# A change to a kernel

A Trainium2 kernel in Tile. Each change is traced through the code before it is run; then its result is given, and at the end why.

## The inputs

From the reference program:

~~~python
D_MODEL = 2048
BATCH = 1
SEQ = 512
DEPTH = 1
DEC_BATCH = 8
DEC_SEQ = 1
PAST_LEN = 4096
PAGE_SIZE = 128
MIX_WIDTH = D_MODEL
DN_WIDTH = MIX_WIDTH // 2
DN_HEADS = 8
DN_HEAD_DIM = DN_WIDTH // DN_HEADS
CONV_W = 4
CHUNK = 64
POOL_WIDTH = MIX_WIDTH - DN_WIDTH
POOL_WINDOWS = (2, 4, 8, 16)
N_POOL_GROUPS = len(POOL_WINDOWS)
POOL_GROUP = POOL_WIDTH // N_POOL_GROUPS
POOL_BUF = max(POOL_WINDOWS) - 1
D_FF = -(-8 * D_MODEL // (3 * 256)) * 256
IN_COLS = 4 * DN_WIDTH + 2 * DN_HEADS + POOL_WIDTH
EPS = 1e-6
kernel_name = "hymba_gdn_pool_decoder_step"
_drawn_inputs = setup_inputs
def setup_inputs(seed: int = 0) -> dict:
    key = jax.random.key(seed)
    ks = jax.random.split(key, 20)
    f32 = jnp.float32
    def nrm(k, shape, scale):
        return jax.random.normal(k, shape, f32) * scale
    x_prompt = nrm(ks[0], (BATCH, SEQ, D_MODEL), 1.0)
    x_sample = nrm(ks[1], (DEC_BATCH, DEC_SEQ, D_MODEL), 1.0)
    state_delta = nrm(ks[2], (DEPTH, DEC_BATCH, DN_HEADS, DN_HEAD_DIM, DN_HEAD_DIM), DN_HEAD_DIM ** -0.5)
    state_conv = nrm(ks[3], (DEPTH, DEC_BATCH, CONV_W - 1, 3 * DN_WIDTH), 1.0)
    state_pool = nrm(ks[4], (DEPTH, DEC_BATCH, POOL_BUF, POOL_WIDTH), 1.0)
    norm_mix = 1.0 + nrm(ks[5], (DEPTH, D_MODEL), 0.02)
    w_in = nrm(ks[6], (DEPTH, D_MODEL, IN_COLS), D_MODEL ** -0.5)
    conv_w = nrm(ks[7], (DEPTH, CONV_W, 3 * DN_WIDTH), CONV_W ** -0.5)
    a_log = jnp.log(jax.random.uniform(ks[8], (DEPTH, DN_HEADS), f32, 1.0, 16.0))
    dt = jnp.exp(jax.random.uniform(ks[9], (DEPTH, DN_HEADS), f32, math.log(1e-3), math.log(1e-1)))
    dt_bias = dt + jnp.log(-jnp.expm1(-dt))
    dn_norm = 1.0 + nrm(ks[10], (DEPTH, DN_HEAD_DIM), 0.02)
    w_pool = nrm(ks[11], (DEPTH, N_POOL_GROUPS, POOL_GROUP, POOL_GROUP), POOL_GROUP ** -0.5)
    pool_scale = 1.0 + nrm(ks[12], (DEPTH, POOL_WIDTH), 0.1)
    w_out = nrm(ks[13], (DEPTH, MIX_WIDTH, D_MODEL), (2 * DEPTH * MIX_WIDTH) ** -0.5)
    norm_ffn = 1.0 + nrm(ks[14], (DEPTH, D_MODEL), 0.02)
    w_gate_up = nrm(ks[15], (DEPTH, D_MODEL, 2 * D_FF), D_MODEL ** -0.5)
    w_down = nrm(ks[16], (DEPTH, D_FF, D_MODEL), (2 * DEPTH * D_FF) ** -0.5)
    norm_final = 1.0 + nrm(ks[17], (D_MODEL,), 0.02)
    return {"x_prompt": x_prompt, "x_sample": x_sample,
            "state_delta": state_delta, "state_conv": state_conv, "state_pool": state_pool,
            "norm_mix": norm_mix, "w_in": w_in, "conv_w": conv_w, "a_log": a_log,
            "dt_bias": dt_bias, "dn_norm": dn_norm, "w_pool": w_pool, "pool_scale": pool_scale,
            "w_out": w_out, "norm_ffn": norm_ffn, "w_gate_up": w_gate_up, "w_down": w_down,
            "norm_final": norm_final}
def setup_inputs(seed=0):
    import zlib
    import numpy as np
    out = dict(_drawn_inputs(seed))
    spreads = {}
    factors = {'dn_norm': 8.0, 'norm_ffn': 5.457, 'norm_final': 2.816}
    for name, (base, spread) in spreads.items():
        noise = np.random.default_rng([zlib.crc32(name.encode()), seed]).standard_normal(out[name].shape)
        drawn = base * np.exp(spread * noise) if base else spread * noise
        out[name] = __import__('jax').numpy.asarray(drawn.astype(out[name].dtype))
    for name, factor in factors.items():
        out[name] = (out[name] * factor).astype(out[name].dtype)
    return out
~~~

## The kernel

This version passes the check below. Parts that the changes do not touch are left out, as marked.

~~~python
from contextlib import ExitStack
import concourse.bass as bass
import concourse.tile as tile
from concourse import mybir
from concourse._compat import with_exitstack
from concourse.masks import make_identity
F32 = mybir.dt.float32
F32R = mybir.dt.float32r
I32 = mybir.dt.int32
AF = mybir.ActivationFunctionType
ALU = mybir.AluOpType
AX = mybir.AxisListType
PSUM = bass.MemoryType.PSUM
DRAM = bass.MemoryType.DRAM
P = 128
D = 2048
KT = D // P
NB = 8
SEQ = 512
NTOK = NB + SEQ
H = 8
NCH = 4
FF = 5632
FT = FF // P
EPS = 1e-6
POOLBUF = 15
CHUNKS = ((0, 264), (264, 520))
GROUPS = (11, 11, 11, 11)
HG = 8
BUFS = {
# ... lines 31 to 33 left out
SKEW = 3
AHEAD = 2000
@with_exitstack
def decoder_kernel(ctx, tc, x_prompt, x_sample, state_delta, state_conv, state_pool, norm_mix, w_in,
                   conv_w, a_log, dt_bias, dn_norm, w_pool, pool_scale, w_out, norm_ffn, w_gate_up,
                   w_down, norm_final, y_prompt, y_sample, nd_prompt, nc_prompt, np_prompt,
                   nd_sample, nc_sample, np_sample):
    nc = tc.nc
    te, act, dve, pool, sp = nc.tensor, nc.scalar, nc.vector, nc.gpsimd, nc.sync
    const = ctx.enter_context(tc.tile_pool(name="const", bufs=1))
    dram = ctx.enter_context(tc.tile_pool(name="dram", bufs=1, space=DRAM))
    ps_mm = ctx.enter_context(tc.tile_pool(name="ps_mm", bufs=3, space=PSUM))
    ps_dn = ctx.enter_context(tc.tile_pool(name="ps_dn", bufs=5, space=PSUM))
    wpl = ctx.enter_context(tc.tile_pool(name="wpl", bufs=3))
    big = ctx.enter_context(tc.tile_pool(name="big", bufs=1))
    def pst():
        return ps_dn.tile([P, 512], F32, tag="dn", name="dn")
    ident = const.tile([P, P], F32, name="ident")
    make_identity(nc, ident)
    ones = const.tile([P, P], F32, name="ones")
    pool.memset(ones, 1.0)
    triu = const.tile([P, P], F32, name="triu")
    pool.affine_select(out=triu, in_=ones, compare_op=ALU.is_ge, fill=0.0, base=0,
                       pattern=[[1, P]], channel_multiplier=-1)
    stril = const.tile([P, P], F32, name="stril")
    pool.affine_select(out=stril, in_=ones, compare_op=ALU.is_gt, fill=0.0, base=0,
                       pattern=[[-1, P]], channel_multiplier=1)
    mneg = const.tile([P, P], F32, name="mneg")
# ... lines 62 to 64 left out
    striu = const.tile([P, P], F32, name="striu")
    pool.affine_select(out=striu, in_=ones, compare_op=ALU.is_gt, fill=0.0, base=0,
                       pattern=[[1, P]], channel_multiplier=-1)
    i32 = const.tile([P, 32], F32, name="i32")
    s32 = const.tile([P, 32], F32, name="s32")
    for q in range(4):
        r = slice(32 * q, 32 * q + 32)
        pool.tensor_copy(i32[r, :], ident[r, r])
        pool.tensor_copy(s32[r, :], striu[r, r])
    mhalf = const.tile([P, 8], F32, name="mhalf")
    pool.memset(mhalf, -0.5)
    epst = const.tile([P, 1], F32, name="epst")
    pool.memset(epst, EPS)
    xh = big.tile([P, KT, NTOK], F32R, name="xh")
    xl = big.tile([P, KT, NTOK], F32R, name="xl")
    mixa = big.tile([P, 8, NTOK], F32, name="mixa")
    mixb = big.tile([P, 8, NTOK], F32, name="mixb")
    mix = [mixa[:, k, :] for k in range(8)] + [mixb[:, k, :] for k in range(8)]
    xhk = [xh[:, k, :] for k in range(KT)]
    xlk = [xl[:, k, :] for k in range(KT)]
    xs_d = dram.tile([KT, P, NTOK], F32, name="xs_d")
    def granule(view, k0, n, mcols):
        raw = wpl.tile([P, HG * P], F32, tag="raw", name="raw")
        hi = wpl.tile([P, HG * P], F32R, tag="hi", name="hi")
        lo = wpl.tile([P, HG * P], F32R, tag="lo", name="lo")
        f = n * mcols
        with tc.high_priority(offset=AHEAD):
            sp.dma_start(raw[:, :f].rearrange("p (k c) -> p k c", k=n), view[:, k0:k0 + n, :])
            act.copy(hi[:, :f], raw[:, :f])
            dve.tensor_tensor(lo[:, :f], raw[:, :f], hi[:, :f].bitcast(F32), op=ALU.subtract)
        return (hi[:, :f].rearrange("p (k c) -> p k c", k=n),
                lo[:, :f].rearrange("p (k c) -> p k c", k=n))
    def weights(view, K):
        ng = -(-K // HG)
        sizes = [K // ng + (1 if i < K % ng else 0) for i in range(ng)]
        out = []
        k0 = 0
        for n in sizes:
            hi, lo = granule(view, k0, n, P)
            for j in range(n):
                out.append((hi[:, j, :], lo[:, j, :]))
            k0 += n
        return out
    def product(w, hi, lo, evict, korder=None):
        K = len(w)
        ks = list(range(K)) if korder is None else korder
        acc = [ps_mm.tile([P, c1 - c0], F32, tag="mm", name="mm") for c0, c1 in CHUNKS]
        def step(ci, i):
            c0, c1 = CHUNKS[ci]
            k = ks[i]
            wh, wl = w[k]
            te.matmul(acc[ci], wh, hi[k][:, c0:c1], start=(i == 0), stop=False)
            te.matmul(acc[ci], wh, lo[k][:, c0:c1], start=False, stop=False)
            te.matmul(acc[ci], wl, hi[k][:, c0:c1], start=False, stop=(i == K - 1))
            if i == K - 1:
                with tc.high_priority(offset=AHEAD):
                    evict(ci, c0, c1, acc[ci])
        for i in range(K + SKEW):
            if i < K:
                step(0, i)
            if i >= SKEW:
                step(1, i - SKEW)
    def split(hi, lo, src):
        act.copy(hi, src)
        dve.tensor_tensor(lo, src, hi.bitcast(F32), op=ALU.subtract)
    def pow_mhalf(out, src):
        n = src.shape[0]
        pool.tensor_tensor(out, src, mhalf[:n, :src.shape[1]], op=ALU.pow)
    def rsqrt_wide(r, v, t):
        act.activation(t, v, AF.Sqrt)
        dve.reciprocal(r, t)
        dve.tensor_tensor(t, v, r, op=ALU.mult)
        dve.tensor_tensor(t, t, r, op=ALU.mult)
        dve.tensor_scalar(t, t, -0.5, 1.5, op0=ALU.mult, op1=ALU.add)
        dve.tensor_tensor(r, r, t, op=ALU.mult)
    def win_view(c0):
        return w_in[0].rearrange("(k p) c -> p k c", p=P)[:, :, c0:c0 + P]
    prm = const.tile([P, 160], F32, name="prm")
    with tc.tile_pool(name="ph0", bufs=2) as ph0:
        xts = []
        for ti in range(5):
            xt = ph0.tile([NB if ti == 0 else P, D], F32, name="xt", bufs=5)
            src = x_sample.rearrange("b s d -> (b s) d") if ti == 0 else x_prompt[0][P * (ti - 1):P * ti, :]
            sp.dma_start(xt, src)
            xts.append(xt)
        pr1 = ph0.tile([P, P], F32, name="pr1", bufs=1)
        pr2 = ph0.tile([32, P], F32, name="pr2", bufs=1)
        sp.dma_start(pr1[0:96, :], conv_w[0].rearrange("i (t p) -> (i t) p", p=P))
        sp.dma_start(pr1[96:112, :], norm_mix[0].rearrange("(t p) -> t p", p=P))
        sp.dma_start(pr1[112:128, :], norm_ffn[0].rearrange("(t p) -> t p", p=P))
        sp.dma_start(pr2[0:16, :], norm_final.rearrange("(t p) -> t p", p=P))
        sp.dma_start(pr2[16:24, :], pool_scale[0].rearrange("(t p) -> t p", p=P))
        sp.dma_start(pr2[24:25, :], dn_norm[0:1, :])
        ptp = pst()
        te.transpose(ptp[:, 0:128], pr1, ident)
        te.transpose(ptp[:, 128:153], pr2[:25, :], ident[:25, :25])
        dve.tensor_copy(prm[:, 0:153], ptp[:, 0:153])
        def cw(i, t):
            return prm[:, i * 24 + t:i * 24 + t + 1]
        def nmix(k):
            return prm[:, 96 + k:97 + k]
        def nffn(k):
            return prm[:, 112 + k:113 + k]
        def nfin(k):
            return prm[:, 128 + k:129 + k]
        def pscale(k):
            return prm[:, 144 + k:145 + k]
        dnw = prm[:, 152:153]
        ss0 = ph0.tile([P, 8], F32, name="ss0", bufs=1)
        rs0 = ph0.tile([P, 8], F32, name="rs0", bufs=1)
        rb = ph0.tile([P, NTOK], F32, name="rb", bufs=1)
        for ti in range(5):
            n, c0 = (NB, 0) if ti == 0 else (P, NB + P * (ti - 1))
            cs = slice(c0, c0 + n)
            xt = xts[ti]
            sq = ph0.tile([P, D], F32, name="sq", bufs=1)
            act.activation(sq[:n, :], xt[:n, :], AF.Square, accum_out=ss0[:n, ti:ti + 1])
            dve.tensor_scalar(ss0[:n, ti:ti + 1], ss0[:n, ti:ti + 1], 1.0 / D, EPS, op0=ALU.mult, op1=ALU.add)
            pow_mhalf(rs0[:n, ti:ti + 1], ss0[:n, ti:ti + 1])
            dg = ph0.tile([P, P], F32, name="dg")
            dve.tensor_scalar(dg[:n, :n], ident[:n, :n], rs0[:n, ti:ti + 1], None, op0=ALU.mult)
            pb = pst()
            te.matmul(pb[:, :n], ones[:n, :], dg[:n, :n], start=True, stop=True)
            dve.tensor_copy(rb[:, cs], pb[:, :n])
            for kg in range(4):
                pt = pst()
                ptv = pt[:, :4 * n].rearrange("p (k c) -> p k c", k=4)
                for kk in range(4):
                    k = 4 * kg + kk
                    te.transpose(ptv[:, kk, :], xt[:n, k * P:(k + 1) * P], ident[:n, :n])
                stg = ph0.tile([P, 512], F32, name="stg")
                sv = stg[:, :4 * n].rearrange("p (k c) -> p k c", k=4)
                act.copy(sv, ptv)
                sp.dma_start(xs_d[4 * kg:4 * kg + 4, :, cs].rearrange("k p c -> p k c"), sv)
                xm = ph0.tile([P, 512], F32, name="xm")
                xv = xm[:, :4 * n].rearrange("p (k c) -> p k c", k=4)
                for kk in range(4):
                    dve.scalar_tensor_tensor(xv[:, kk, :], ptv[:, kk, :], nmix(4 * kg + kk), rb[:, cs],
                                             op0=ALU.mult, op1=ALU.mult)
                hv = xh[:, 4 * kg:4 * kg + 4, cs]
                act.copy(hv, xv)
                (pool if kg % 2 else dve).tensor_tensor(xl[:, 4 * kg:4 * kg + 4, cs], xv, hv.bitcast(F32),
                                                        op=ALU.subtract)
    HB = H * NB
    u_d = dram.tile([HB, P], F32, name="u_d")
    kns = const.tile([P, H, NB], F32, name="kns")
    sgb = const.tile([P, 2, H, NB], F32, name="sgb")
    with ExitStack() as p1:
        gt = p1.enter_context(tc.tile_pool(name="gt", bufs=1))
        d1 = p1.enter_context(tc.tile_pool(name="d1", bufs=1))
        def d1tile(tag, shape, name, dtype=F32):
            return d1.tile(shape, dtype, tag=tag, name=name, bufs=BUFS[tag])
        def scratch(*tags):
            width = {"nb": 1024, "u": 1024}
            tiles = [[d1tile(t, [P, width.get(t, SEQ)], "sc_" + t), 0] for t in tags]
            def take(n):
                for x in tiles:
                    if x[1] + n <= x[0].shape[1]:
                        x[1] += n
                        return x[0][:, x[1] - n:x[1]]
                raise ValueError(n)
            return take
        gcs = gt.tile([P, NCH, H], F32, name="gcs")
        negc = gt.tile([P, NCH, H], F32, name="negc")
        edec = gt.tile([P, NCH, H], F32, name="edec")
        egl = gt.tile([P, NCH, H], F32, name="egl")
        btok = gt.tile([P, 5, H], F32, name="btok")
        gcr_d = dram.tile([H, SEQ], F32, name="gcr_d")
        def gates():
            take = scratch("aq", "g3")
            wba_raw = d1tile("s0", [P, KT, 16], "wba_raw")
            sp.dma_start(wba_raw, w_in[0].rearrange("(k p) c -> p k c", p=P)[:, :, 4096:4112])
            wba = d1tile("kd", [P, KT, 32], "wba", F32R)
            split(wba[:, :, 0:16], wba[:, :, 16:32], wba_raw)
            bas = d1tile("s0", [32, NTOK], "bas")
            for c0, c1 in CHUNKS:
                pa = ps_mm.tile([P, c1 - c0], F32, tag="mm", name="mm")
                for k in range(KT):
                    te.matmul(pa[:32, :], wba[:, k, :], xh[:, k, c0:c1], start=(k == 0), stop=False)
                    te.matmul(pa[:32, :], wba[:, k, :], xl[:, k, c0:c1], start=False, stop=(k == KT - 1))
                dve.tensor_copy(bas[:, c0:c1], pa[:32, :])
            pt = pst()
            for c in range(NCH):
                te.transpose(pt[:, 32 * c:32 * c + 32], bas[:, NB + P * c:NB + P * (c + 1)], ident[:32, :32])
            pt2 = pst()
            te.transpose(pt2[:NB, 0:32], bas[:, 0:NB], ident[:32, :32])
            bt2 = take(160).rearrange("p (c j) -> p c j", c=5)
            dve.memset(bt2[:, 4, :], 0.0)
            dve.tensor_copy(bt2[:, 0:4, :], pt[:, 0:128].rearrange("p (c j) -> p c j", c=4))
            dve.tensor_copy(bt2[:NB, 4, :], pt2[:NB, 0:32])
            bt = take(80).rearrange("p (c j) -> p c j", c=5)
# ... lines 256 to 260 left out
            eb = take(5 * H).rearrange("p (c h) -> p c h", c=5)
            dve.tensor_scalar(eb, bt[:, :, 0:8], -80.0, None, op0=ALU.max)
            act.activation(eb, eb, AF.Exp, scale=-1.0)
            dve.tensor_scalar(eb, eb, 1.0, None, op0=ALU.add)
# ... lines 265 to 315 left out
        scv = gt.tile([P, 24, NB], F32, name="scv")
        spv = gt.tile([P, NB, 8], F32, name="spv")
        ccs = gt.tile([P, NB, 24], F32, name="ccs")
        ccp = gt.tile([P, 3, 24], F32, name="ccp")
        pcs = gt.tile([P, NB, 8], F32, name="pcs")
        pcp = gt.tile([P, POOLBUF, 8], F32, name="pcp")
        kqs = gt.tile([P, H, NB, 2], F32, name="kqs")
        vsm = gt.tile([P, H, NB], F32, name="vsm")
        rcnt = gt.tile([P, 4, 16], F32, name="rcnt")
        def states():
            take = scratch("u", "nb")
            sct = take(576).rearrange("p (b i t) -> p b i t", b=NB, i=3)
            scf = sct.rearrange("p b i t -> p (b i t)")
            rows = state_conv[0].rearrange("b i (t p) -> (b i t) p", p=P)
            for j in range(5):
                n = min(P, 576 - P * j)
                nt = d1tile("R", [P, P], "nt")
                sp.dma_start(nt[:n, :], rows[P * j:P * j + n, :])
                pt = pst()
                te.transpose(pt[:, :n], nt[:n, :], ident[:n, :n])
                dve.tensor_copy(scf[:, P * j:P * j + n], pt[:, :n])
            tm = take(192).rearrange("p (t b) -> p t b", t=24)
            for i in range(3):
                wv = prm[:, i * 24:(i + 1) * 24].rearrange("p (t o) -> p t o", o=1).broadcast_to([P, 24, NB])
                sv = sct[:, :, i, :].rearrange("p b t -> p t b")
                if i == 0:
                    pool.tensor_tensor(scv, sv, wv, op=ALU.mult)
                else:
                    pool.tensor_tensor(tm, sv, wv, op=ALU.mult)
                    pool.tensor_tensor(scv, scv, tm, op=ALU.add)
            spt = take(960).rearrange("p (b j t) -> p b j t", b=NB, j=POOLBUF)
            spf = spt.rearrange("p b j t -> p (b j t)")
            rows = state_pool[0].rearrange("b j (t p) -> (b j t) p", p=P)
            for j in range(8):
                n = min(P, 960 - P * j)
                nt = d1tile("R", [P, P], "nt")
                sp.dma_start(nt[:n, :], rows[P * j:P * j + n, :])
                pt = pst()
                te.transpose(pt[:, :n], nt[:n, :], ident[:n, :n])
                dve.tensor_copy(spf[:, P * j:P * j + n], pt[:, :n])
            for gi in range(4):
                win = 2 << gi
                for t in (2 * gi, 2 * gi + 1):
                    dve.tensor_reduce(spv[:, :, t:t + 1],
                                      spt[:, :, 16 - win:15, t].rearrange("p b (j o) -> p b o j", o=1),
                                      axis=AX.X, op=ALU.add)
            it = d1tile("ys", [P, 16], "it", I32)
            pool.iota(it, pattern=[[1, 16]], base=1, channel_multiplier=0)
            itf = take(16)
            dve.tensor_copy(itf, it)
            dve.reciprocal(itf, itf)
            for gi in range(4):
                dve.tensor_scalar(rcnt[:, gi, :], itf, float(2 << gi), None, op0=ALU.mult)
            sp.dma_start(nc_sample[0, :, 0:2, :], state_conv[0, :, 1:3, :])
            sp.dma_start(np_sample[0, :, 0:14, :], state_pool[0, :, 1:15, :])
        utfs = []
        for i in range(2):
            ut = gt.tile([P, 2, NCH, P], F32, name=f"utf{i}")
            pool.memset(ut, 0.0)
            utfs.append(ut)
        sck = gt.tile([P, H, 3, NCH], F32, name="sck")
        nd_d = dram.tile([H, 4, NCH, 32, 32], F32, name="nd_d")
        ud_d = dram.tile([H, 4, 2, NCH, 32, 32], F32, name="ud_d")
        def v3(a):
            return a.rearrange("p (c j) -> p c j", c=NCH)
        def bc3(a):
            return a.rearrange("p (c o) -> p c o", o=1).broadcast_to([P, NCH, P])
        def ck(c):
            return slice(P * c, P * (c + 1))
        def qkv_tile(sec, h, out, between=None):
            t = sec * 8 + h
            w = weights(win_view(sec * 1024 + h * P), KT)
            ext = d1tile("ext", [P, 3 + SEQ], "ext")
            pool.memset(ext[:, 0:3], 0.0)
            def evict(ci, c0, c1, acc):
                if ci == 0:
                    act.copy(ext[:, 3:3 + 256], acc[:, NB:264])
                    dve.tensor_copy(ccs[:, :, t], acc[:, 0:NB])
                else:
                    act.copy(ext[:, 3 + 256:3 + 512], acc)
            product(w, xhk, xlk, evict)
            if between is not None:
                between()
            y = d1tile("y", [P, SEQ], "y")
            dve.tensor_scalar(y, ext[:, 0:SEQ], cw(0, t), None, op0=ALU.mult)
            for i in range(1, 4):
                dve.scalar_tensor_tensor(y, ext[:, i:i + SEQ], cw(i, t), y, op0=ALU.mult, op1=ALU.add)
            act.activation(out, y, AF.Silu)
            pool.tensor_copy(ccp[:, :, t], ext[:, SEQ:SEQ + 3])
            ys = d1tile("ys", [P, NB], "ys")
            dve.scalar_tensor_tensor(ys, ccs[:, :, t], cw(3, t), scv[:, t, :], op0=ALU.mult, op1=ALU.add)
            dst = vsm[:, h, :] if sec == 2 else kqs[:, h, :, 1 - sec]
            act.activation(dst, ys, AF.Silu)
        def decay(h):
            gcb = d1tile("g3", [P, SEQ], "gcb")
            sp.dma_start(gcb, gcr_d[h:h + 1, :].broadcast_to([P, SEQ]))
            dm = d1tile("g3", [P, SEQ], "dm")
            for c in range(NCH):
                dve.scalar_tensor_tensor(dm[:, ck(c)], gcb[:, ck(c)], gcs[:, c, h:h + 1], mneg,
                                         op0=ALU.subtract, op1=ALU.min)
            act.activation(dm, dm, AF.Exp)
            return gcb, dm
        def squares(src, ss):
            junk = d1tile("junk", [P, P], "junk")
            for c in range(NCH):
                act.activation(junk, src[:, ck(c)], AF.Square, accum_out=ss[:, c:c + 1])
        def keys(h, kT, nn, kd):
            _, dm = decay(h)
            ktp = pst()
            for c in range(NCH):
                te.transpose(ktp[:, ck(c)], kT[:, ck(c)], ident)
            ss = d1tile("ss", [P, NCH], "ss")
            squares(ktp, ss)
            dve.tensor_scalar(ss, ss, EPS, None, op0=ALU.add)
            rr = d1tile("rr", [P, NCH], "rr")
            pow_mhalf(rr, ss)
            fk, ik, ad = sck[:, h, 0, :], sck[:, h, 1, :], sck[:, h, 2, :]
            dve.tensor_tensor(fk, rr, rr, op=ALU.mult)
            dve.tensor_tensor(fk, fk, btok[:, 0:4, h], op=ALU.mult)
            dve.tensor_tensor(ik, ss, rr, op=ALU.mult)
            dve.tensor_tensor(ad, fk, edec[:, :, h], op=ALU.mult)
            gp_ = pst()
            for c in range(NCH):
                te.matmul(gp_[:, ck(c)], kT[:, ck(c)], kT[:, ck(c)], start=True, stop=True)
            for c in range(NCH):
                dve.scalar_tensor_tensor(nn[:, ck(c)], gp_[:, ck(c)], fk[:, c:c + 1], dm[:, ck(c)],
                                         op0=ALU.mult, op1=ALU.mult)
            dve.tensor_tensor(v3(kd), v3(ktp), bc3(ad), op=ALU.mult)
            nn3 = v3(nn)
            for q in range(4):
                r = slice(32 * q, 32 * q + 32)
                sp.dma_start(nd_d[h, q].rearrange("c s j -> s c j"), nn3[r, :, r])
            for q in range(4):
                r = slice(32 * q, 32 * q + 32)
                pool.memset(nn3[r, :, r], 0.0)
        def eliminate(b):
            hs = slice(4 * b, 4 * b + 4)
            nb = d1tile("nb", [64, 32, 32], "nb")
            sp.dma_start(nb.rearrange("p s j -> p (s j)"), nd_d[hs].rearrange("h q c s j -> (h q c) (s j)"))
            u = d1tile("u", [64, 32, 32], "u")
            uf = u.rearrange("p s j -> p (s j)")
            pool.memset(uf, 0.0)
            pool.memset(uf[:, 0:1024:33], 1.0)
            for t in range(31, 0, -1):
                w = 32 - t
                tm = d1tile("tm", [64, 256], "tm")
                tv = tm[:, 0:t * w].rearrange("p (s j) -> p s j", j=w)
                dve.tensor_tensor(tv, nb[:, 0:t, t:t + 1].broadcast_to([64, t, w]),
                                  u[:, t:t + 1, t:32].broadcast_to([64, t, w]), op=ALU.mult)
                dve.tensor_tensor(u[:, 0:t, t:32], u[:, 0:t, t:32], tv, op=ALU.subtract)
            sp.dma_start(ud_d[hs, :, 0].rearrange("h q c s j -> (h q) c (s j)"), uf)
            ut = d1tile("nb", [64, 32, 32], "ut")
            pool.tensor_copy(ut, u.rearrange("p s j -> p j s"))
            sp.dma_start(ud_d[hs, :, 1].rearrange("h q c s j -> (h q) c (s j)"), ut.rearrange("p s j -> p (s j)"))
        def delta(h, qT, kT, vT, nn, kd):
# ... lines 471 to 516 left out
            S = None
            for c in range(NCH):
                if S is None:
                    R = vs[:, ck(c)]
                else:
# ... lines 522 to 526 left out
                    R = Rt
                wp = pst()
                te.matmul(wp[:, 0:P], cur[:, ck(c)], R, start=True, stop=True)
                W = d1tile("W", [P, P], "W")
# ... lines 531 to 540 left out
                S = S2
# ... lines 542 to 576 left out
        def sample_product(h):
            pk = pst()
            for hf in range(2):
                s0 = d1tile("kd", [P, 4, P], "s0")
                sp.dma_start(s0, state_delta[0, 4 * hf:4 * hf + 4, h].rearrange("b k v -> k b v"))
                for j in range(4):
                    b = 4 * hf + j
                    te.matmul(pk[:, 2 * b:2 * b + 2], s0[:, j, :], kqs[:, h, b, :], start=True, stop=True)
            dve.tensor_copy(smp["kq"][:, 16 * h:16 * h + 16], pk[:, 0:16])
# ... lines 586 to 616 left out
        def conv_out():
            with tc.tile_pool(name="co", bufs=1) as co:
                for half in range(2):
                    pt = pst()
                    te.transpose(pt[:96, 0:P], ccs[:, 4 * half:4 * half + 4, :].rearrange("p b t -> p (b t)"), ident)
                    st = co.tile([96, P], F32, name="st", bufs=2)
# ... lines 623 to 628 left out
                st = co.tile([96, P], F32, name="st", bufs=2)
                dve.tensor_copy(st[:72, :], pt[:72, 0:P])
                sp.dma_start(nc_prompt[0, 0].rearrange("j (t p) -> (j t) p", p=P), st[:72, :])
        def z_tile(h):
            w = weights(win_view(3072 + h * P), KT)
            def evict(ci, c0, c1, acc):
                act.activation(mix[h][:, c0:c1], acc, AF.Silu)
            product(w, xhk, xlk, evict)
        wpv = w_pool[0].rearrange("g (k p) c -> p g k c", p=P)
        def pool_tile(t, dh, dl):
            gi = t // 2
            win = 2 << gi
            w = weights(win_view(4112 + t * P), KT)
            pe0 = d1tile("s0", [P, 528], "pe0")
            pool.memset(pe0[:, 0:15], 0.0)
            pw = d1tile("s2", [P, NTOK], "pw")
            def evict(ci, c0, c1, acc):
                if ci == 0:
                    act.copy(pe0[:, 15:15 + 256], acc[:, NB:264])
                    dve.tensor_copy(pcs[:, :, t], acc[:, 0:NB])
                else:
                    act.copy(pe0[:, 15 + 256:15 + 512], acc)
            product(w, xhk, xlk, evict)
            pool.tensor_copy(pcp[:, :, t], pe0[:, 512:527])
            cur = pe0
            d = 1
            while d < win:
                lo = 15 - (win - 2 * d)
                nxt = d1tile("g3", [P, 528], "pes")
                pool.tensor_tensor(nxt[:, lo:527], cur[:, lo:527], cur[:, lo - d:527 - d], op=ALU.add)
                cur = nxt
                d *= 2
            pool.tensor_tensor(cur[:, 15:15 + win - 1], cur[:, 15:15 + win - 1], rcnt[:, gi, 0:win - 1], op=ALU.mult)
            dve.scalar_tensor_tensor(pw[:, NB:NTOK], cur[:, 15:527], 1.0 / win, pe0[:, 15:527],
                                     op0=ALU.mult, op1=ALU.subtract)
            dve.tensor_tensor(pw[:, 0:NB], spv[:, :, t], pcs[:, :, t], op=ALU.add)
            dve.scalar_tensor_tensor(pw[:, 0:NB], pw[:, 0:NB], 1.0 / win, pcs[:, :, t],
                                     op0=ALU.mult, op1=ALU.subtract)
            split(dh[t % 2], dl[t % 2], pw)
        def pool_mix(gi, dh, dl):
            hi, lo = granule(wpv[:, gi], 0, 2, 256)
            for mo in range(2):
                w = [(hi[:, k, mo * P:(mo + 1) * P], lo[:, k, mo * P:(mo + 1) * P]) for k in range(2)]
                m = 8 + 2 * gi + mo
                def evict(ci, c0, c1, acc, m=m):
                    act.activation(mix[m][:, c0:c1], acc, AF.Copy, scale=pscale(m - 8))
                product(w, dh, dl, evict)
        def pool_out():
            with tc.tile_pool(name="po", bufs=1) as po:
                pt = pst()
                te.transpose(pt[:64, 0:P], pcs.rearrange("p b t -> p (b t)"), ident)
                st = po.tile([P, P], F32, name="st", bufs=2)
                dve.tensor_copy(st[:64, :], pt[:64, 0:P])
                for b in range(NB):
                    sp.dma_start(np_sample[0, b, 14, :].rearrange("(t p) -> t p", p=P), st[8 * b:8 * b + 8, :])
                pt = pst()
                te.transpose(pt[:120, 0:P], pcp.rearrange("p j t -> p (j t)"), ident)
                st = po.tile([P, P], F32, name="st", bufs=2)
                dve.tensor_copy(st[:120, :], pt[:120, 0:P])
                sp.dma_start(np_prompt[0, 0].rearrange("j (t p) -> (j t) p", p=P), st[:120, :])
        def first():
            gates()
            states()
        for b in range(2):
            hs = range(4 * b, 4 * b + 4)
            kds = {}
            for h in hs:
                kds[h] = d1tile("kd", [P, SEQ], "kd")
                kT, nn = mixb[:, h % 4, 0:SEQ], mixb[:, 4 + h % 4, 0:SEQ]
                qkv_tile(1, h, kT, between=first if h == 0 else None)
                keys(h, kT, nn, kds[h])
            eliminate(b)
            for h in hs:
                z_tile(h)
            for h in hs:
                kT, nn = mixb[:, h % 4, 0:SEQ], mixb[:, 4 + h % 4, 0:SEQ]
                qT = d1tile("s0", [P, SEQ], "qT")
                vT = d1tile("s2", [P, SEQ], "vT")
                qkv_tile(0, h, qT)
                qkv_tile(2, h, vT)
                delta(h, qT, kT, vT, nn, kds[h])
        conv_out()
        sample_norms()
# ... lines 712 to 723 left out
    f = ctx.enter_context(tc.tile_pool(name="f", bufs=2))
    sqa = const.tile([P, NTOK], F32, name="sqa")
    for k in range(KT):
        for c0, c1 in CHUNKS:
            split(xh[:, k, c0:c1], xl[:, k, c0:c1], mix[k][:, c0:c1])
    wov = w_out[0].rearrange("(k p) c -> p k c", p=P)
    def add_squares(m, c0, c1):
        sq = f.tile([P, 264], F32, tag="sq", name="sq")
        if m == 0:
            act.activation(sqa[:, c0:c1], mix[m][:, c0:c1], AF.Square)
        else:
            act.activation(sq[:, :c1 - c0], mix[m][:, c0:c1], AF.Square)
            dve.tensor_tensor(sqa[:, c0:c1], sqa[:, c0:c1], sq[:, :c1 - c0], op=ALU.add)
    def sample_state(h, hf):
        bs = slice(4 * hf, 4 * hf + 4)
        s0 = f.tile([P, 4, P], F32, tag="s0", name="s0")
        sp.dma_start(s0, state_delta[0, bs, h].rearrange("b k v -> k b v"))
        ub = f.tile([P, 4, P], F32, tag="ub", name="ub")
# ... lines 742 to 744 left out
        for j in range(4):
            b = 4 * hf + j
            dve.tensor_scalar(ub[:, j, :], ub[:, j, :], kns[:, h, b:b + 1], None, op0=ALU.mult)
            dve.scalar_tensor_tensor(ub[:, j, :], s0[:, j, :], sgb[:, 0, h, b:b + 1], ub[:, j, :],
                                     op0=ALU.mult, op1=ALU.add)
        sp.dma_start(nd_sample[0, bs, h].rearrange("b k v -> k b v"), ub)
    for m in range(KT):
        w = weights(wov[:, :, m * P:(m + 1) * P], KT)
        xr = f.tile([P, NTOK], F32, tag="xr", name="xr")
        sp.dma_start(xr, xs_d[m])
        def evict(ci, c0, c1, acc, m=m, xr=xr):
            dve.tensor_tensor(mix[m][:, c0:c1], acc, xr[:, c0:c1], op=ALU.add)
            add_squares(m, c0, c1)
        product(w, xhk, xlk, evict)
        sample_state(*divmod(m, 2))
    for c0, c1 in CHUNKS:
# ... lines 761 to 764 left out
    rb2 = f.tile([P, NTOK], F32, name="rb2", bufs=1)
    with tc.tile_pool(name="r2", bufs=1) as r2:
        v2 = r2.tile([P, NTOK], F32, name="v2")
        for c0, c1 in CHUNKS:
# ... lines 769 to 771 left out
        rsqrt_wide(rb2, v2, r2.tile([P, NTOK], F32, name="t2"))
    ap = ctx.enter_context(tc.tile_pool(name="ap", bufs=1))
    gmax = max(GROUPS)
    ah = ap.tile([P, gmax, NTOK], F32R, name="ah")
    al_ = ap.tile([P, gmax, NTOK], F32R, name="al_")
# ... lines 777 to 781 left out
    for gi, gn in enumerate(GROUPS):
        for j in range(gn):
            ft = f0 + j
            sg = f.tile([P, NTOK], F32, tag="sg", name="sg")
            w = weights(wgv[:, :, ft * P:(ft + 1) * P], KT)
            def evict(ci, c0, c1, acc, sg=sg):
                tt = f.tile([P, 264], F32, tag="tt", name="tt")[:, :c1 - c0]
                dve.tensor_tensor(tt, acc, rb2[:, c0:c1], op=ALU.mult)
                act.activation(sg[:, c0:c1], tt, AF.Silu)
                pool.tensor_tensor(sg[:, c0:c1], sg[:, c0:c1], rb2[:, c0:c1], op=ALU.mult)
            product(w, xhk, xlk, evict)
            w = weights(wgv[:, :, FF + ft * P:FF + (ft + 1) * P], KT)
            def evict(ci, c0, c1, acc, sg=sg, j=j):
                dve.tensor_tensor(sg[:, c0:c1], acc, sg[:, c0:c1], op=ALU.mult)
                split(ah[:, j, c0:c1], al_[:, j, c0:c1], sg[:, c0:c1])
            product(w, xhk, xlk, evict)
        last = gi == len(GROUPS) - 1
        for m in range(KT):
            w = weights(wdv[:, f0:f0 + gn, m * P:(m + 1) * P], gn)
            def evict(ci, c0, c1, acc, m=m, last=last):
                dve.tensor_tensor(mix[m][:, c0:c1], mix[m][:, c0:c1], acc, op=ALU.add)
                if last:
                    add_squares(m, c0, c1)
                    act.activation(mix[m][:, c0:c1], mix[m][:, c0:c1], AF.Copy, scale=nfin(m))
            product(w, ahk, alk, evict)
        f0 += gn
    for ti in range(5):
# ... lines 809 to 814 left out
        sv = f.tile([P, 1], F32, tag="sv", name="sv")
        rv = f.tile([P, 1], F32, tag="rv", name="rv")
        dve.tensor_scalar(sv[:n], pn[:n, 0:1], 1.0 / D, EPS, op0=ALU.mult, op1=ALU.add)
        pow_mhalf(rv[:n], sv[:n])
        for hf in range(2):
            ot = wpl.tile([P, HG * P], F32, tag="raw", name="raw")
# ... lines 821 to 830 left out
_INS = ['x_prompt', 'x_sample', 'state_delta', 'state_conv', 'state_pool', 'norm_mix', 'w_in', 'conv_w',
        'a_log', 'dt_bias', 'dn_norm', 'w_pool', 'pool_scale', 'w_out', 'norm_ffn', 'w_gate_up', 'w_down',
        'norm_final']
_OUTS = [((1, 512, 2048), 'float32'), ((8, 1, 2048), 'float32'), ((1, 1, 8, 128, 128), 'float32'),
         ((1, 1, 3, 3072), 'float32'), ((1, 1, 15, 1024), 'float32'), ((1, 8, 8, 128, 128), 'float32'),
         ((1, 8, 3, 3072), 'float32'), ((1, 8, 15, 1024), 'float32')]
def kernel(**inputs):
# ... lines 838 to 844 left out
    for name in _INS:
        a = _np.ascontiguousarray(inputs[name])
        arrays[f"in_{name}_dram"] = a
        args.append(nc.dram_tensor(f"in_{name}_dram", a.shape, _mybir.dt.from_np(a.dtype), kind="ExternalInput").ap())
    for i, (shape, dtype) in enumerate(_OUTS):
        dt = _mybir.dt.from_np(_np.dtype(dtype))
        args.append(nc.dram_tensor(f"out_{i}_dram", shape, dt, kind="ExternalOutput").ap())
# ... lines 852 to 856 left out
~~~

## The check

Each version is built for the chip and then run in the instruction-level simulator with its race detector on. The run must end, and the outputs must be finite and agree with the reference within bounds. A version can fail by a data race, a semaphore race, a deadlock, NaN or inf, wrong values, a read of memory that it has not written, or a refusal by the build. The simulator fills memory that was never written with NaN and refuses most reads of bytes that still belong to an earlier tile. Tile gives a tile its slot at its first write; tiles of one tag take their slots in the order in which the code first writes them, while other ready work may be reordered; a deadlock over slots is found when the kernel is built. The race detector takes semaphore waits and drains, with what follows from them, as order. Queue order serves between TensorE's matmuls and transposes, except in the row-tile case below; on another engine it does not order a compute instruction's write after an earlier compute instruction's read, whatever the distance. It also counts as data races, when nothing orders them, two engines on one PSUM bank and 32-partition quadrant, reads included; two matmuls from different row tiles of one tiling mode into one bank and quadrant; and two Pool instructions in which different Q7 cores both read or both write the same 16 partitions, the cores being counted from each operand's start partition. A wait on an engine's compute instruction covers its earlier compute instructions. Most reads of SBUF or PSUM bytes last written under another tensor's name are refused, padding included.

## Change 1, to the kernel above

~~~diff
--- before.py
+++ after.py
@@ -83,47 +83,57 @@
     xhk = [xh[:, k, :] for k in range(KT)]
     xlk = [xl[:, k, :] for k in range(KT)]
     xs_d = dram.tile([KT, P, NTOK], F32, name="xs_d")
-    def granule(view, k0, n, mcols):
+    def granule(view, k0, n, mcols, parts=None):
         raw = wpl.tile([P, HG * P], F32, tag="raw", name="raw")
         hi = wpl.tile([P, HG * P], F32R, tag="hi", name="hi")
         lo = wpl.tile([P, HG * P], F32R, tag="lo", name="lo")
         f = n * mcols
-        with tc.high_priority(offset=AHEAD):
+        def load():
             sp.dma_start(raw[:, :f].rearrange("p (k c) -> p k c", k=n), view[:, k0:k0 + n, :])
+        def cut():
             act.copy(hi[:, :f], raw[:, :f])
             dve.tensor_tensor(lo[:, :f], raw[:, :f], hi[:, :f].bitcast(F32), op=ALU.subtract)
+        if parts is None:
+            with tc.high_priority(offset=AHEAD):
+                load()
+                cut()
+        else:
+            parts.append((load, cut))
         return (hi[:, :f].rearrange("p (k c) -> p k c", k=n),
                 lo[:, :f].rearrange("p (k c) -> p k c", k=n))
-    def weights(view, K):
+    def weights(view, K, parts=None):
         ng = -(-K // HG)
         sizes = [K // ng + (1 if i < K % ng else 0) for i in range(ng)]
         out = []
         k0 = 0
         for n in sizes:
-            hi, lo = granule(view, k0, n, P)
+            hi, lo = granule(view, k0, n, P, parts)
             for j in range(n):
                 out.append((hi[:, j, :], lo[:, j, :]))
             k0 += n
         return out
-    def product(w, hi, lo, evict, korder=None):
+    def accumulators():
+        return [ps_mm.tile([P, c1 - c0], F32, tag="mm", name="mm") for c0, c1 in CHUNKS]
+    def step(acc, w, hi, lo, ci, k):
+        c0, c1 = CHUNKS[ci]
+        wh, wl = w[k]
+        te.matmul(acc[ci], wh, hi[k][:, c0:c1], start=(k == 0), stop=False)
+        te.matmul(acc[ci], wh, lo[k][:, c0:c1], start=False, stop=False)
+        te.matmul(acc[ci], wl, hi[k][:, c0:c1], start=False, stop=(k == len(w) - 1))
+    def product(w, hi, lo, evict):
         K = len(w)
-        ks = list(range(K)) if korder is None else korder
-        acc = [ps_mm.tile([P, c1 - c0], F32, tag="mm", name="mm") for c0, c1 in CHUNKS]
-        def step(ci, i):
-            c0, c1 = CHUNKS[ci]
-            k = ks[i]
-            wh, wl = w[k]
-            te.matmul(acc[ci], wh, hi[k][:, c0:c1], start=(i == 0), stop=False)
-            te.matmul(acc[ci], wh, lo[k][:, c0:c1], start=False, stop=False)
-            te.matmul(acc[ci], wl, hi[k][:, c0:c1], start=False, stop=(i == K - 1))
-            if i == K - 1:
-                with tc.high_priority(offset=AHEAD):
-                    evict(ci, c0, c1, acc[ci])
+        acc = accumulators()
+        def finish(ci):
+            with tc.high_priority(offset=AHEAD):
+                evict(ci, *CHUNKS[ci], acc[ci])
         for i in range(K + SKEW):
             if i < K:
-                step(0, i)
+                step(acc, w, hi, lo, 0, i)
+                if i == K - 1:
+                    finish(0)
             if i >= SKEW:
-                step(1, i - SKEW)
+                step(acc, w, hi, lo, 1, i - SKEW)
+        finish(1)
     def split(hi, lo, src):
         act.copy(hi, src)
         dve.tensor_tensor(lo, src, hi.bitcast(F32), op=ALU.subtract)
@@ -140,71 +150,122 @@
     def win_view(c0):
         return w_in[0].rearrange("(k p) c -> p k c", p=P)[:, :, c0:c0 + P]
     prm = const.tile([P, 160], F32, name="prm")
-    with tc.tile_pool(name="ph0", bufs=2) as ph0:
-        xts = []
-        for ti in range(5):
-            xt = ph0.tile([NB if ti == 0 else P, D], F32, name="xt", bufs=5)
-            src = x_sample.rearrange("b s d -> (b s) d") if ti == 0 else x_prompt[0][P * (ti - 1):P * ti, :]
-            sp.dma_start(xt, src)
-            xts.append(xt)
+    def cw(i, t):
+        return prm[:, i * 24 + t:i * 24 + t + 1]
+    def nmix(k):
+        return prm[:, 96 + k:97 + k]
+    def nffn(k):
+        return prm[:, 112 + k:113 + k]
+    def nfin(k):
+        return prm[:, 128 + k:129 + k]
+    def pscale(k):
+        return prm[:, 144 + k:145 + k]
+    dnw = prm[:, 152:153]
+    with tc.tile_pool(name="ph0", bufs=2) as ph0, tc.high_priority(offset=10 * AHEAD), tc.manual_schedule():
+        xts = {}
         pr1 = ph0.tile([P, P], F32, name="pr1", bufs=1)
         pr2 = ph0.tile([32, P], F32, name="pr2", bufs=1)
-        sp.dma_start(pr1[0:96, :], conv_w[0].rearrange("i (t p) -> (i t) p", p=P))
-        sp.dma_start(pr1[96:112, :], norm_mix[0].rearrange("(t p) -> t p", p=P))
-        sp.dma_start(pr1[112:128, :], norm_ffn[0].rearrange("(t p) -> t p", p=P))
-        sp.dma_start(pr2[0:16, :], norm_final.rearrange("(t p) -> t p", p=P))
-        sp.dma_start(pr2[16:24, :], pool_scale[0].rearrange("(t p) -> t p", p=P))
-        sp.dma_start(pr2[24:25, :], dn_norm[0:1, :])
-        ptp = pst()
-        te.transpose(ptp[:, 0:128], pr1, ident)
-        te.transpose(ptp[:, 128:153], pr2[:25, :], ident[:25, :25])
-        dve.tensor_copy(prm[:, 0:153], ptp[:, 0:153])
-        def cw(i, t):
-            return prm[:, i * 24 + t:i * 24 + t + 1]
-        def nmix(k):
-            return prm[:, 96 + k:97 + k]
-        def nffn(k):
-            return prm[:, 112 + k:113 + k]
-        def nfin(k):
-            return prm[:, 128 + k:129 + k]
-        def pscale(k):
-            return prm[:, 144 + k:145 + k]
-        dnw = prm[:, 152:153]
         ss0 = ph0.tile([P, 8], F32, name="ss0", bufs=1)
         rs0 = ph0.tile([P, 8], F32, name="rs0", bufs=1)
         rb = ph0.tile([P, NTOK], F32, name="rb", bufs=1)
-        for ti in range(5):
-            n, c0 = (NB, 0) if ti == 0 else (P, NB + P * (ti - 1))
-            cs = slice(c0, c0 + n)
-            xt = xts[ti]
-            sq = ph0.tile([P, D], F32, name="sq", bufs=1)
-            act.activation(sq[:n, :], xt[:n, :], AF.Square, accum_out=ss0[:n, ti:ti + 1])
+        span = {0: (0, NB), **{t: (NB + P * (t - 1), NB + P * t) for t in range(1, 5)}}
+        def load_x(ti):
+            xts[ti] = ph0.tile([NB if ti == 0 else P, D], F32, name="xt", bufs=5)
+            src = x_sample.rearrange("b s d -> (b s) d") if ti == 0 else x_prompt[0][P * (ti - 1):P * ti, :]
+            sp.dma_start(xts[ti], src)
+        def rstd(ti):
+            c0, c1 = span[ti]
+            n = c1 - c0
+            sq = ph0.tile([P, D], mybir.dt.bfloat16, name="sq", bufs=1)
+            act.activation(sq[:n, :], xts[ti], AF.Square, accum_out=ss0[:n, ti:ti + 1])
             dve.tensor_scalar(ss0[:n, ti:ti + 1], ss0[:n, ti:ti + 1], 1.0 / D, EPS, op0=ALU.mult, op1=ALU.add)
             pow_mhalf(rs0[:n, ti:ti + 1], ss0[:n, ti:ti + 1])
             dg = ph0.tile([P, P], F32, name="dg")
             dve.tensor_scalar(dg[:n, :n], ident[:n, :n], rs0[:n, ti:ti + 1], None, op0=ALU.mult)
             pb = pst()
             te.matmul(pb[:, :n], ones[:n, :], dg[:n, :n], start=True, stop=True)
-            dve.tensor_copy(rb[:, cs], pb[:, :n])
-            for kg in range(4):
-                pt = pst()
-                ptv = pt[:, :4 * n].rearrange("p (k c) -> p k c", k=4)
+            dve.tensor_copy(rb[:, c0:c1], pb[:, :n])
+        class Block:
+            def __init__(self, ti, kg):
+                self.ti, self.kg = ti, kg
+                self.c0, self.c1 = span[ti]
+                self.n = self.c1 - self.c0
+                self.ks = slice(4 * kg, 4 * kg + 4)
+            def turn(self):
+                self.pt = pst()
+                v = self.v3(self.pt)
                 for kk in range(4):
-                    k = 4 * kg + kk
-                    te.transpose(ptv[:, kk, :], xt[:n, k * P:(k + 1) * P], ident[:n, :n])
-                stg = ph0.tile([P, 512], F32, name="stg")
-                sv = stg[:, :4 * n].rearrange("p (k c) -> p k c", k=4)
-                act.copy(sv, ptv)
-                sp.dma_start(xs_d[4 * kg:4 * kg + 4, :, cs].rearrange("k p c -> p k c"), sv)
-                xm = ph0.tile([P, 512], F32, name="xm")
-                xv = xm[:, :4 * n].rearrange("p (k c) -> p k c", k=4)
+                    k = 4 * self.kg + kk
+                    te.transpose(v[:, kk, :], xts[self.ti][:, k * P:(k + 1) * P], ident[:self.n, :self.n])
+            def v3(self, t):
+                return t[:, :4 * self.n].rearrange("p (k c) -> p k c", k=4)
+            def fetch(self):
+                self.stg = self.v3(ph0.tile([P, 512], F32, name="stg", bufs=4))
+                act.copy(self.stg, self.v3(self.pt))
+                sp.dma_start(xs_d[self.ks, :, self.c0:self.c1].rearrange("k p c -> p k c"), self.stg)
+            def norm(self):
+                self.xm = self.v3(ph0.tile([P, 512], F32, name="xm", bufs=4))
                 for kk in range(4):
-                    dve.scalar_tensor_tensor(xv[:, kk, :], ptv[:, kk, :], nmix(4 * kg + kk), rb[:, cs],
-                                             op0=ALU.mult, op1=ALU.mult)
-                hv = xh[:, 4 * kg:4 * kg + 4, cs]
-                act.copy(hv, xv)
-                (pool if kg % 2 else dve).tensor_tensor(xl[:, 4 * kg:4 * kg + 4, cs], xv, hv.bitcast(F32),
-                                                        op=ALU.subtract)
+                    dve.scalar_tensor_tensor(self.xm[:, kk, :], self.stg[:, kk, :], nmix(4 * self.kg + kk),
+                                             rb[:, self.c0:self.c1], op0=ALU.mult, op1=ALU.mult)
+            def high(self):
+                act.copy(xh[:, self.ks, self.c0:self.c1], self.xm)
+            def low(self, eng):
+                eng.tensor_tensor(xl[:, self.ks, self.c0:self.c1], self.xm,
+                                  xh[:, self.ks, self.c0:self.c1].bitcast(F32), op=ALU.subtract)
+        load_x(1)
+        sp.dma_start(pr1[96:112, :], norm_mix[0].rearrange("(t p) -> t p", p=P))
+        sp.dma_start(pr1[112:128, :], norm_ffn[0].rearrange("(t p) -> t p", p=P))
+        sp.dma_start(pr1[0:96, :], conv_w[0].rearrange("i (t p) -> (i t) p", p=P))
+        load_x(2)
+        load_x(0)
+        load_x(3)
+        load_x(4)
+        parts = []
+        w_first = weights(win_view(1024), KT, parts)
+        for load, cut in parts:
+            load()
+        sp.dma_start(pr2[0:16, :], norm_final.rearrange("(t p) -> t p", p=P))
+        sp.dma_start(pr2[16:24, :], pool_scale[0].rearrange("(t p) -> t p", p=P))
+        sp.dma_start(pr2[24:25, :], dn_norm[0:1, :])
+        ptp = pst()
+        te.transpose(ptp[:, 0:128], pr1, ident)
+        dve.tensor_copy(prm[:, 0:128], ptp[:, 0:128])
+        blocks = [Block(ti, kg) for ti in (1, 2, 0) for kg in range(4)]
+        blocks += [Block(ti, kg) for kg in range(4) for ti in (3, 4)]
+        acc_first = accumulators()
+        n = len(blocks)
+        rstd(1)
+        for i in range(n + 3):
+            if i < n:
+                blocks[i].turn()
+                blocks[i].fetch()
+                if i == 1:
+                    rstd(2)
+                if i == 4:
+                    rstd(0)
+                if i == 6:
+                    rstd(3)
+                if i == 8:
+                    rstd(4)
+                blocks[i].norm()
+            if i == 8:
+                parts[0][1]()
+            if i == 11:
+                parts[1][1]()
+            if 1 <= i <= n:
+                blocks[i - 1].high()
+            if 2 <= i <= n + 1:
+                blocks[i - 2].low((dve, pool, pool)[i % 3])
+            if i >= 12 and i < 16:
+                for k in range(4 * (i - 12), 4 * (i - 11)):
+                    step(acc_first, w_first, xhk, xlk, 0, k)
+            if i >= 16 and i % 2 == 0:
+                for k in range(2 * (i - 16), 2 * (i - 14)):
+                    step(acc_first, w_first, xhk, xlk, 1, k)
+        ptq = pst()
+        te.transpose(ptq[:, 0:25], pr2[:25, :], ident[:25, :25])
+        dve.tensor_copy(prm[:, 128:153], ptq[:, 0:25])
     HB = H * NB
     u_d = dram.tile([HB, P], F32, name="u_d")
     kns = const.tile([P, H, NB], F32, name="kns")
@@ -382,9 +443,8 @@
             return a.rearrange("p (c o) -> p c o", o=1).broadcast_to([P, NCH, P])
         def ck(c):
             return slice(P * c, P * (c + 1))
-        def qkv_tile(sec, h, out, between=None):
+        def qkv_tile(sec, h, out, done=None):
             t = sec * 8 + h
-            w = weights(win_view(sec * 1024 + h * P), KT)
             ext = d1tile("ext", [P, 3 + SEQ], "ext")
             pool.memset(ext[:, 0:3], 0.0)
             def evict(ci, c0, c1, acc):
@@ -393,9 +453,11 @@
                     dve.tensor_copy(ccs[:, :, t], acc[:, 0:NB])
                 else:
                     act.copy(ext[:, 3 + 256:3 + 512], acc)
-            product(w, xhk, xlk, evict)
-            if between is not None:
-                between()
+            if done is None:
+                product(weights(win_view(sec * 1024 + h * P), KT), xhk, xlk, evict)
+            else:
+                for ci, (c0, c1) in enumerate(CHUNKS):
+                    evict(ci, c0, c1, done[ci])
             y = d1tile("y", [P, SEQ], "y")
             dve.tensor_scalar(y, ext[:, 0:SEQ], cw(0, t), None, op0=ALU.mult)
             for i in range(1, 4):
@@ -686,16 +748,16 @@
                 st = po.tile([P, P], F32, name="st", bufs=2)
                 dve.tensor_copy(st[:120, :], pt[:120, 0:P])
                 sp.dma_start(np_prompt[0, 0].rearrange("j (t p) -> (j t) p", p=P), st[:120, :])
-        def first():
-            gates()
-            states()
         for b in range(2):
             hs = range(4 * b, 4 * b + 4)
             kds = {}
             for h in hs:
                 kds[h] = d1tile("kd", [P, SEQ], "kd")
                 kT, nn = mixb[:, h % 4, 0:SEQ], mixb[:, 4 + h % 4, 0:SEQ]
-                qkv_tile(1, h, kT, between=first if h == 0 else None)
+                qkv_tile(1, h, kT, done=acc_first if h == 0 else None)
+                if h == 0:
+                    gates()
+                    states()
                 keys(h, kT, nn, kds[h])
             eliminate(b)
             for h in hs:
~~~

### Trace

1. Hunks in order.
 - `granule` gains `parts`; load and cut become closures. Tags raw, hi, lo in wpl, 3 slots each.
 - `weights` passes `parts` on.
 - `product` loses `korder`; `accumulators` and `step` move out. Tag mm in ps_mm, 3 banks.
 - Phase 0 is rewritten under `tc.manual_schedule()`: class `Block`, `sq` in bf16, `stg` and `xm` with 4 slots, `norm` reading `stg`, `prm` filled in two parts, and the first key product interleaved into `acc_first`.
 - `qkv_tile` swaps `between` for `done`.
 - The main loop calls `gates()` and `states()` after `qkv_tile` for h = 0, not inside it.

2. Do the closures in `granule` bind the right tiles? `load` and `cut` capture raw, hi, lo, f, k0 and n, which are locals of one `granule` call. K = 16 and HG = 8 give ng = 2 and sizes [8, 8], so there are two calls and two separate cells. The later `n = len(blocks)` is a local of the outer function and `granule` has n as a parameter. Two of three slots are taken in each of raw, hi and lo. Each slice is 8 × 128 = 1024 columns, the full tile.

3. `product` after the change: for K = 16 and SKEW = 3, i runs 0..18. `step(…, 0, i)` for i = 0..15, then `finish(0)` at i = 15; chunk 1 gets k = 0 at i = 3 and k = 15 at i = 18, then `finish(1)`. For K = 2 (`pool_mix`), i runs 0..4, with chunk 0 finished at i = 1 and chunk 1 at i = 4. Start is set at k = 0 and stop at k = `len(w) - 1`, the same flags as before since no printed caller gives `korder`.

4. Phase 0, parameters. `nmix(k)` reads `prm` columns 96..111. Are they written before `norm`? `te.transpose(ptp[:, 0:128], pr1, ident)` and `dve.tensor_copy(prm[:, 0:128], ptp[:, 0:128])` come before the loop, and pr1 rows 0..95, 96..111 and 112..127 are loaded before that. Columns 128..152 are written after the loop from `ptq`; their users `nfin`, `pscale` and `dnw` occur later. Rows 0..24 of pr2 are all loaded before `ptq`. Closed by those copies.

5. Is `rb` ready for each block's `norm`? Blocks 0..3 are ti = 1, with `rstd(1)` before the loop. Blocks 4..7 are ti = 2, with `rstd(2)` at i = 1. Blocks 8..11 are ti = 0, with `rstd(0)` at i = 4. Block 12 is ti = 3 and block 13 is ti = 4, with `rstd(3)` at i = 6 and `rstd(4)` at i = 8. All precede.

6. Slots of `stg` and `xm`. At trip i, `norm` writes block i's xm, `high` reads i-1 and `low` reads i-2. At i = 4 the slot of block 0 is reused; its `low` was traced at i = 2. At i = 19 the slot of block 15 is reused, its `low` having come at i = 17. `stg` is read by the DMA and by `norm`, both within trip i. Banks from `pst()` are freed by `act.copy(self.stg, …)` in the same trip, so 5 banks suffice in program order, the rstd `pb` included.

7. Do the interleaved matmuls read xh and xl after they are written? Chunk 0 covers columns 0:264, which are ti = 0, 1, 2. At i = 12, k = 0..3 needs blocks 0, 4 and 8; block 8's `low` was at i = 10. At i = 15, k = 12..15 needs block 11, whose `low` was at i = 13. Chunk 1 covers 264:520, ti = 3 and 4. At i = 16, k = 0..3 needs blocks 12 and 13, with `low` of 13 at i = 15. At i = 18, k = 4..7 needs block 15, `low` at i = 17. At i = 22, k = 12..15 needs block 19, `low` at i = 21. The loop ends at i = 22 because n + 3 = 23. The weights are cut at i = 8 and i = 11; the first use of the second granule is k = 8 at i = 14. Every k is covered once per chunk.

8. Operand legality. `low` runs on DVE or Pool with xm, xh and xl all in SBUF, so Pool touches no PSUM. `sq` in bf16 is a discarded SBUF output; the sum goes to `ss0`, which is F32, and the Trainium skill says the accumulator adds the fp32 results. The two accumulators occupy two of three mm banks until the evictions in `qkv_tile`, which precede the `ps_mm` tiles of `gates`. No slot cycle appears in the printed order.

9. `qkv_tile` with h = 0, sec = 1: t = 8. Under `done`, `evict` runs for both chunks and writes ext columns 3..258 and 259..514 and `ccs[:, :, 8]`. Columns 0:3 come from the memset. So `y` reads written bytes, and `cw(i, 8)` lies in columns below 96.

10. The removed block: `if between is not None: between()` stood between `product` and `y`. It ran `gates()` and `states()` before the tail of `qkv_tile`. What in the tail needs them? The line `dve.scalar_tensor_tensor(ys, ccs[:, :, t], cw(3, t), scv[:, t, :], op0=ALU.mult, op1=ALU.add)` reads `scv[:, 8, :]`.

11. Who writes `scv`? `scv = gt.tile([P, 24, NB], …)` only allocates it. The printed writers are in `states()`: `pool.tensor_tensor(scv, sv, wv, op=ALU.mult)` at i = 0 and the two later adds. In the new loop, `qkv_tile(1, 0, …)` is traced completely, then `if h == 0: gates(); states()`. So the read of `scv[:, 8, :]` is traced before the first write of the tile.

12. Can Tile move the read after the write? Dependencies follow the traced order, so the read comes first and the write in `states` is a write after read, which must wait for it. Nothing supplies a value earlier: no memset of `scv` is printed, and `gates()`, partly left out, is also called after the read and is defined before `scv` is created. For h = 1..7 the read follows `states()`, so only t = 8 is affected.

13. What does the read meet? The `scv` tile has had no first write, so no data exists under its name. Its bytes are either untouched or last written under a phase 0 tile, whose pool ended before `gt` opened. Either way it is a read of unwritten or foreign bytes. If it got through, NaN or stale data would flow through Silu into `kqs[:, 0, :, 0]`.

14. Remaining places: `keys` for h = 0 reads `btok`, `edec` and `gcr_d` from `gates`, partly left out, and still follows `gates()`. `gates` reads only xh, xl and its own loads in the printed lines.

15. Weighing: the phase 0 reordering holds on every trip traced. The fault is the moved `states()` call, leaving `scv` without a writer before its first reader on every schedule. The version is forecast to fail at that read, as access to memory never written under that name; a NaN result is the less likely label for the same fault.

Verdict before the run: it reads memory that it has not written, or goes out of bounds (chance of passing: 3 in 100).

### Result

The version read memory that it had not written, or went out of bounds.

~~~text
RuntimeError: Attempt to read data for sbuf tensor scv_614 (id: 94) accessed memory that's potentially conflicting with
  - pr2_116 (line 167, id: 22)
~~~

## Trying a fix

Steps 10 to 13 found this fault. `scv_614` (id 94) is the unwritten `scv`; `pr2_116` (id 22), made at line 167, is the phase 0 tile on conflicting bytes. Both calls return after the evictions, freeing acc_first's banks for `gates` and filling `scv` before `ys`.

~~~diff
--- before.py
+++ after.py
@@ -459,4 +459,6 @@
                 for ci, (c0, c1) in enumerate(CHUNKS):
                     evict(ci, c0, c1, done[ci])
+                gates()
+                states()
             y = d1tile("y", [P, SEQ], "y")
             dve.tensor_scalar(y, ext[:, 0:SEQ], cw(0, t), None, op0=ALU.mult)
@@ -756,7 +758,4 @@
                 kT, nn = mixb[:, h % 4, 0:SEQ], mixb[:, 4 + h % 4, 0:SEQ]
                 qkv_tile(1, h, kT, done=acc_first if h == 0 else None)
-                if h == 0:
-                    gates()
-                    states()
                 keys(h, kT, nn, kds[h])
             eliminate(b)
~~~

The writes of `scv` now precede its first read, and only h = 0 of section 1 takes this branch, so both calls run once. First writes of shared tags such as `ys` and `s0` return to the order of the passing kernel, which makes a slot cycle unlikely. The remaining risk is a race or wrong value that the stopped run did not reach. Chance of passing: 86 in 100.

The patched version passed the check.

The pass confirms the cure: `scv` has its writers traced before `ys` reads it, with the rewritten phase 0 left as it was; the patched version was not run on a chip. What it gives up is the place of `gates()` after the tail of `qkv_tile`. No printed line of that tail needs `gates()`, so moving `states()` alone may do; no run shown tested that alone. Of the two tags that the try names, only `ys` had lost its order in change 1: the tail of `qkv_tile` writes no `s0` tile.

## Why change 1 failed

The deciding rule is in the stated check: most reads of bytes last written under another tensor's name are refused, as this one was. Before the change, `between=first` ran `states()` ahead of the tail, so Tile had a traced write for the read to wait on. A chip would compute a wrong value: leftover bytes would pass through Silu into `kqs[:, 0, :, 0]`, the sample key of head 0 (not run).

The trace in hindsight. Steps 10 to 13 decided it. One side remark is false: step 14 says that `gates` reads only xh, xl and its own loads in the printed lines, but its transposes also read `ident`, which is built at the start, so the forecast is not affected. Step 13 left open whether the bytes were untouched or from phase 0; the message shows that some of them were from phase 0. The first failure left the values of the phase 0 schedule of steps 5 to 8 unsettled. The patched version keeps that schedule whole, so its pass supports it, in the simulator only.

To carry over. When a callback that ran in the middle of a function is moved after the call, list every tile the callback writes and check whether the function's remaining lines read one of them, or write a tile that the callback reads or writes, since Tile orders a read only behind writes already traced.
